# A change to a kernel

A Trainium2 kernel in Tile. Each change is traced through the code before it is run; then its result is given, and at the end why.

## The inputs

From the reference program:

~~~python
D_MODEL = 1024
BATCH = 1
SEQ = 128
DEPTH = 2
DEC_BATCH = 1
DEC_SEQ = 512
PAST_LEN = 128
GRID_W = 64
ATTN_BLOCK = 128
WINDOW = 128
SGU_CHUNK = 128
RET_CHUNK = 128
HEAD_DIM = 64
GROUP_WIDTH = D_MODEL // 4
A_HEADS = GROUP_WIDTH // HEAD_DIM
A_KV_HEADS = A_HEADS // 2
A_GROUP = A_HEADS // A_KV_HEADS
B_HEADS = 4
B_HEAD_DIM = GROUP_WIDTH // B_HEADS
C_HEADS = 4
C_HEAD_DIM = GROUP_WIDTH // C_HEADS
D_GROUPS = 4
D_GROUP_DIM = GROUP_WIDTH // D_GROUPS
POOL_WINDOWS = (2, 4, 8, 16)
D_FF = 2816
CONV_W = 3
ROPE_BASE = 10000.0
LN_EPS = 1e-5
NEG_INF = -1e30
SPLIT_SIZES = (GROUP_WIDTH, A_KV_HEADS * HEAD_DIM, A_KV_HEADS * HEAD_DIM,
               GROUP_WIDTH, GROUP_WIDTH,
               GROUP_WIDTH, GROUP_WIDTH, GROUP_WIDTH, GROUP_WIDTH, GROUP_WIDTH,
               GROUP_WIDTH)
IN_WIDTH = sum(SPLIT_SIZES)
kernel_name = "hybrid_prefix_diffusion_step"
F32 = jnp.float32
_first_inputs = setup_inputs
_narrow_inputs = setup_inputs
~~~

The reference program's inputs, by name, type and shape:

~~~text
x_prompt: float32 [1, 128, 1024]
x_sample: float32 [1, 512, 1024]
cache_attn_k: float32 [1, 2, 128, 2, 64]
cache_attn_v: float32 [1, 2, 128, 2, 64]
state_ret: float32 [1, 2, 2, 4, 64, 64]
c: float32 [1, 1024]
c_ctx: float32 [1024]
w_ada: float32 [2, 1024, 6144]
b_ada: float32 [2, 6144]
w_in: float32 [2, 1024, 2560]
w_out: float32 [2, 1024, 1024]
attn_sink: float32 [2, 4]
sgu_norm_w: float32 [2, 256]
sgu_norm_b: float32 [2, 256]
sgu_ws: float32 [2, 4, 128, 128]
sgu_bs: float32 [2, 4, 128]
ret_decay: float32 [2, 2, 4]
ret_gn_w: float32 [2, 2, 256]
pool_w: float32 [2, 4, 64, 64]
pool_scale: float32 [2, 256]
ffn_up: float32 [2, 1024, 5632]
ffn_conv_w: float32 [2, 3, 5632]
ffn_conv_b: float32 [2, 5632]
ffn_down: float32 [2, 2816, 1024]
ln_w: float32 [2, 2, 1024]
ln_b: float32 [2, 2, 1024]
~~~

## The kernel

This version passes the check below. Parts that the changes do not touch are left out, as marked.

~~~python
import math
from contextlib import ExitStack
import concourse.bass as bass
import concourse.tile as tile
from concourse import mybir
from concourse._compat import with_exitstack
F32 = mybir.dt.float32
F32R = mybir.dt.float32r
AF = mybir.ActivationFunctionType
ALU = mybir.AluOpType
AX = mybir.AxisListType
P = 128
D = 1024
KD = D // P
DEPTH = 2
NLAT = 512
DFF = 2816
KF = DFF // P
HD = 64
EPS = 1e-5
ALPHA = (2.0 * DEPTH) ** 0.25
SPLITS = (256, 128, 128, 256, 256, 256, 256, 256, 256, 256, 256)
OFFS = [sum(SPLITS[:i]) for i in range(len(SPLITS))]
O_QA, O_KA, O_VA, O_UB, O_VB, O_QC, O_KC, O_VC, O_GF, O_GB, O_PD = OFFS
POOL_WINDOWS = (2, 4, 8, 16)
W = 642
NT = 5
SPLIT_COL = 386
UW = 664
C_ID, C_BD, C_MASK, C_RELF, C_TRIF, C_RELB, C_TRIB = 0, 128, 256, 768, 896, 1024, 1152
C_IQ, C_KC, C_COS, C_SIN, C_PF = 1280, 1536, 1538, 2050, 2562
C_N = 2594
def tcol(t):
    return 0 if t == 0 else 130 + (t - 1) * P
def cond_of(t):
    return 0 if t == 0 else 1
def make_consts():
# ... lines 38 to 57 left out
    for p in range(P):
# ... lines 59 to 63 left out
        c[p, C_SIN:C_SIN + NLAT] = -s if (d % half) < 16 else s
    for g, win in enumerate(POOL_WINDOWS):
        n = P
        tt = np.arange(n)
        cnt = np.minimum(tt + win // 2, n) - np.maximum(tt - win // 2, 0)
        fac = (f32(win) / cnt.astype(f32)).astype(f32)
        rows = slice((g % 2) * HD, (g % 2) * HD + HD)
        b = C_PF + (g // 2) * 16
# ... lines 72 to 75 left out
def kernel_body(
    ctx, tc, x_prompt, x_sample, cache_k, cache_v, state_ret, c_lat, c_ctx,
    w_ada, b_ada, w_in, w_out, attn_sink, sgu_nw, sgu_nb, sgu_ws, sgu_bs, ret_decay, ret_gn_w,
    pool_w, pool_scale, ffn_up, ffn_conv_w, ffn_conv_b, ffn_down, ln_w, ln_b, consts,
    y_prompt, y_sample, new_k, new_v, new_s,
):
    nc = tc.nc
    V, S, G, T = nc.vector, nc.scalar, nc.gpsimd, nc.tensor
    load, side = nc.sync.dma_start, nc.gpsimd.dma_start
    NW, NU = 12, 23
    one = ctx.enter_context(tc.tile_pool(name="one", bufs=1))
    par = ctx.enter_context(tc.tile_pool(name="par", bufs=2))
    stg = ctx.enter_context(tc.tile_pool(name="stg", bufs=3))
    wp = ctx.enter_context(tc.tile_pool(name="wp", bufs=NW))
    up = ctx.enter_context(tc.tile_pool(name="up", bufs=NU))
    sm = ctx.enter_context(tc.tile_pool(name="sm", bufs=8))
    pp = ctx.enter_context(tc.tile_pool(name="pp", bufs=8, space=bass.MemoryType.PSUM))
    drm = ctx.enter_context(tc.tile_pool(name="drm", bufs=2, space=bass.MemoryType.DRAM))
    cnt = [0]
    def nm(p):
        cnt[0] += 1
        return f"{p}{cnt[0]}"
    def unit(shape, name="u"):
        u = up.tile([P, UW], F32, tag="u", name=nm(name))[:, 0:math.prod(shape[1:])]
        if len(shape) == 3:
            u = u.rearrange("p (a b) -> p a b", b=shape[2])
        elif len(shape) == 4:
            u = u.rearrange("p (a b c) -> p a b c", b=shape[2], c=shape[3])
        return u
    def small(n, name="s"):
        return sm.tile([P, n], F32, tag=f"s{n}", name=nm(name))
    def bank(n=512, name="m"):
        return pp.tile([P, 512], F32, tag="m", name=nm(name))[:, 0:n]
    ident = one.tile([P, P], F32, name="ident")
    bd = one.tile([P, P], F32, name="bd")
    epsb = one.tile([P, 1], F32, name="epsb")
    mhalf = one.tile([P, 4], F32, name="mhalf")
    zero = one.tile([P, 2 * KD], F32, name="zero")
    hh = one.tile([P, KD, W], F32R, name="hh")
    hl = one.tile([P, KD, W], F32R, name="hl")
    y8 = one.tile([P, KD, W], F32, name="y8")
    cs = one.tile([P, KD, 2], F32, name="cs")
    scT = one.tile([P, KD, 32], F32, name="scT")
# ... lines 119 to 125 left out
    class Cols:
        n = 2
        def __init__(self, src, c0, regroup=False):
            self.src, self.c0, self.regroup = src, c0, regroup
        def dma(self):
            self.st = stg.tile([P, KD, 256], F32, tag="st", name=nm("st"))
            load(out=self.st, in_=self.src[:, self.c0:self.c0 + 256].rearrange("(k p) c -> p k c", p=P))
        def view(self, u):
            if self.regroup:
                v = self.st.rearrange("p k (kv g d) -> p k kv g d", kv=2, g=2)[:, :, :, u, :]
                return v, (KD, P), lambda w: w.rearrange("p k (kv d) -> p k kv d", kv=2)
            return self.st[:, :, u * P:(u + 1) * P], (KD, P), None
    class Vals(Cols):
        def view(self, u):
            return self.st[:, 4 * u:4 * u + 4, :], (4, 256), None
    class Rows:
        def __init__(self, chunks):
            self.chunks, self.n = chunks, len(chunks) // 2
        def dma(self):
            self.st = stg.tile([P, 4, 512], F32, tag="st", name=nm("st"))
            for j, pieces in enumerate(self.chunks):
                for p0, p1, ap in pieces:
                    load(out=self.st[p0:p1, j, :], in_=ap)
        def view(self, u):
            return self.st[:, 2 * u:2 * u + 2, :], (2, 512), None
    class Later:
        n = 0
        def __init__(self, dma):
            self.dma = dma
    class AdaStage:
        n = 0
        def __init__(self, l, b, k):
            self.l, self.b, self.k = l, b, k
        def dma(self):
            self.st = stg.tile([P, 4, 512], F32, tag="st", name=nm("st"))
            wv = w_ada[self.l].rearrange("(p k) (j n) -> k p j n", k=KD, n=512)
            load(out=self.st, in_=wv[self.k][:, 4 * self.b:4 * self.b + 4, :])
    def split(view, shape, sub, eng):
        wh = wp.tile([P] + list(shape), F32R, tag="w", name=nm("wh"))
        wl = wp.tile([P] + list(shape), F32R, tag="w", name=nm("wl"))
        oh, of, ol = wh, wh.bitcast(F32), wl
        if sub is not None:
            oh, of, ol = sub(oh), sub(of), sub(ol)
        S.activation(out=oh, in_=view, func=AF.Copy)
        eng.tensor_tensor(out=ol, in0=view, in1=of, op=ALU.subtract)
        return wh, wl
    class Stream:
        NB = 3
        def __init__(self):
            self.stages, self.i_dma, self.i_split, self.u_split = [], 0, 0, 0
            self.ready, self.live = [], 0
            self.pool_share = self.clock = self.count = 0
        def add(self, *st):
            self.stages += st
        def start(self):
            while self.i_dma < min(self.NB, len(self.stages)):
                self._dma()
        def _dma(self):
            if self.i_dma < len(self.stages):
                st = self.stages[self.i_dma]
                st.dma()
                st.born = self.clock
                self.i_dma += 1
        def advance(self, limit=99, age=2):
            self.clock += 1
            while self.i_split < self.i_dma and limit > 0:
                st = self.stages[self.i_split]
                if isinstance(st, Later):
                    self.i_split += 1
                    self._dma()
                    continue
                if isinstance(st, AdaStage):
                    if self.clock - st.born < age:
                        break
                    ada_step(st)
                    self.i_split += 1
                    self._dma()
                    limit -= 1
                    continue
                if self.live >= NW // 2:
                    break
                self.count += 1
                eng = G if self.pool_share and self.count % self.pool_share == 0 else V
                self.ready.append(split(*st.view(self.u_split), eng))
                self.live += 1
                limit -= 1
                self.u_split += 1
                if self.u_split == st.n:
                    self.i_split += 1
                    self.u_split = 0
                    self._dma()
        def take(self):
            while not self.ready:
                self.advance(1, 0)
            return self.ready.pop(0)
        def free(self, n=1, limit=99):
            self.live -= n
            self.advance(limit)
    ws = Stream()
    class Ada:
        pass
    adas = {}
    def ada_new(l):
        a = Ada()
        a.modT = par.tile([P, 4, KD, 2], F32, tag="modT", name=nm("modT"))
        a.scratch = drm.tile([2, 2, D], F32, tag="gs", name=nm("gs"))
        adas[l] = a
    def ada_step(st):
        l, b, k = st.l, st.b, st.k
        if l not in adas:
            ada_new(l)
        a = adas[l]
        if k == 0:
            a.row = unit([P, 512], name="row")
            G.memset(a.row, 0.0)
            src = b_ada[l, 2048 * b:2048 * (b + 1)].rearrange("(j n) -> j n", n=512)
            for j in range(4):
                side(out=a.row[32 * j:32 * j + 2, :], in_=src[j].partition_broadcast(2))
            a.ps = bank(name="ada")
        for j in range(4):
            T.matmul(a.ps[32 * j:32 * j + 32, :], scT[:, k, :], st.st[:, j, :],
                     start=(k == 0), stop=(k == KD - 1), tile_position=(0, 32 * j))
        if k == KD - 1:
            V.tensor_tensor(out=a.row, in0=a.ps, in1=a.row, op=ALU.add)
            pending.append([2, lambda: ada_finish(a, b)])
    pending = []
    def flush(now=False):
        for p in list(pending):
            p[0] -= 1
            if now or p[0] <= 0:
                pending.remove(p)
                p[1]()
    def ada_finish(a, b):
        for gate, j0 in {0: [], 1: [(0, 0)], 2: [(1, 2)]}[b]:
            for jj in range(2):
                j = j0 + jj
                side(out=a.scratch[gate, :, jj * 512:(jj + 1) * 512], in_=a.row[32 * j:32 * j + 2, :])
        pt = bank(name="adaT")
        ptv = pt.rearrange("p (q j c) -> p q j c", q=4, j=4)
        for q in range(4):
            T.transpose(pt[:, q * P:(q + 1) * P], a.row[:, q * P:(q + 1) * P], ident)
        for j0, s in {0: [(0, 0), (2, 1)], 1: [(2, 2)], 2: [(0, 3)]}[b]:
            for jj in range(2):
                V.tensor_copy(out=a.modT[:, s, 4 * jj:4 * jj + 4, :], in_=ptv[:, :, j0 + jj, 0:2])
    def gate_tiles(a, gate, h):
        out = []
        for cnd in range(2):
            g = unit([P, 512], name="gate")
            side(out=g, in_=a.scratch[gate, cnd, h * 512:(h + 1) * 512].partition_broadcast(P))
            out.append(g)
        return out
    def params(l):
        rows = unit([P, P], name="prow")
        side(out=rows[0:16, :], in_=ln_w[l].rearrange("a (m p) -> (a m) p", p=P))
        side(out=rows[16:32, :], in_=ln_b[l].rearrange("a (m p) -> (a m) p", p=P))
        side(out=rows[32:34, :], in_=pool_scale[l].rearrange("(m p) -> m p", p=P))
        side(out=rows[34:38, :], in_=ret_gn_w[l].rearrange("a (m p) -> (a m) p", p=P))
        cr = unit([P, 2, P], name="crow")
        side(out=cr[0:88, 0, :], in_=ffn_conv_w[l, 0:2].rearrange("t (f p) -> (t f) p", p=P))
        side(out=cr[0:44, 1, :], in_=ffn_conv_w[l, 2].rearrange("(f p) -> f p", p=P))
        side(out=cr[44:88, 1, :], in_=ffn_conv_b[l].rearrange("(f p) -> f p", p=P))
        return rows, cr
    def params_tiles():
        return (par.tile([P, 38], F32, tag="prm", name=nm("prm")),
                par.tile([P, 4, 44], F32, tag="cwT", name=nm("cwT")))
    def params2(rc, prm, cwT):
        rows, cr = rc
        pt = bank(name="prT")
        T.transpose(pt[:, 0:38], rows[0:38, :], ident[0:38, 0:38])
        T.transpose(pt[:, 128:216], cr[0:88, 0, :], ident[0:88, 0:88])
        T.transpose(pt[:, 256:344], cr[0:88, 1, :], ident[0:88, 0:88])
        V.tensor_copy(out=prm, in_=pt[:, 0:38])
        V.tensor_copy(out=cwT[:, 0:2, :], in_=pt[:, 128:216].rearrange("p (t f) -> p t f", t=2))
        V.tensor_copy(out=cwT[:, 2:4, :], in_=pt[:, 256:344].rearrange("p (t f) -> p t f", t=2))
    def mods(a, prm_ln, which):
        sh, sc = a.modT[:, 2 * which], a.modT[:, 2 * which + 1]
        s = par.tile([P, KD, 2], F32, tag=f"ms{which}", name=nm("ms"))
        V.tensor_scalar(out=s, in0=sc, scalar1=1.0, scalar2=None, op0=ALU.add)
        if prm_ln is None:
            return s, sh
        w, bb = prm_ln
        bcol = par.tile([P, KD, 2], F32, tag=f"mb{which}", name=nm("mb"))
        V.tensor_tensor(out=bcol, in0=s, in1=bb.unsqueeze(2).to_broadcast([P, KD, 2]), op=ALU.mult)
        V.tensor_tensor(out=bcol, in0=bcol, in1=sh, op=ALU.add)
        V.tensor_tensor(out=s, in0=s, in1=w.unsqueeze(2).to_broadcast([P, KD, 2]), op=ALU.mult)
        return s, bcol
    def rstd_of(var, name="rs"):
        v = small(1, name + "v")
        V.tensor_scalar(out=v, in0=var, scalar1=EPS, scalar2=None, op0=ALU.add)
        r = small(1, name)
        G.tensor_tensor(out=r, in0=v, in1=mhalf[:, 0:1], op=ALU.pow)
        return r
    xs = {}
    res = {}
    stats = {}
    def load_res(src, h, only=None, dma=None):
        for t in range(NT) if only is None else (only,):
            x = unit([P, 512], name="xr")
            (dma or side)(out=x, in_=src(t)[:, h * 512:(h + 1) * 512])
            xs[t, h] = x
    def gated(t, ps, gates):
        tmp = unit([P, 512], name="rt")
        V.tensor_tensor(out=tmp, in0=ps, in1=gates[cond_of(t)], op=ALU.mult)
        return tmp
    def resid(t, h, ps, gates, scaled, tmp=None):
        x = xs[t, h]
        if tmp is None:
            tmp = gated(t, ps, gates)
        if scaled:
            V.tensor_tensor(out=x, in0=x, in1=tmp, op=ALU.add)
        else:
            V.scalar_tensor_tensor(out=x, in0=x, scalar=ALPHA, in1=tmp, op0=ALU.mult, op1=ALU.add)
        if h == 0:
            stats[t] = sm.tile([P, 2, 6], F32, tag="bn", name=nm("bn"))
        V.bn_stats(out=stats[t][:, h, :], in_=x)
    def moments(t):
        mv = small(2, "mv")
        V.bn_aggr(out=mv, in_=stats[t])
        v = small(1, "ve")
        V.tensor_scalar(out=v, in0=mv[:, 1:2], scalar1=EPS, scalar2=None, op0=ALU.add)
        r = small(1, "r")
        G.tensor_tensor(out=r, in0=v, in1=mhalf[:, 0:1], op=ALU.pow)
        return mv, r
    def norm(t):
        mv, r = moments(t)
        neg = small(1, "neg")
        V.tensor_scalar(out=neg, in0=mv[:, 0:1], scalar1=-1.0, scalar2=None, op0=ALU.mult)
        nb = small(1, "nb")
        G.tensor_tensor(out=nb, in0=neg, in1=r, op=ALU.mult)
        rn[t] = (r, nb)
    rn = {}
    def normalize(t):
        r, nb = rn.pop(t)
        for h in range(2):
            S.activation(out=xs[t, h], in_=xs[t, h], func=AF.Identity, scale=r, bias=nb)
    def norm_out(t, lnwb, dst):
        mv, r = moments(t)
        lw, lb = lnwb
        for h in range(2):
            x = xs.pop((t, h))
            V.scalar_tensor_tensor(out=x, in0=x, scalar=mv[:, 0:1], in1=lw[h], op0=ALU.subtract, op1=ALU.mult)
            V.scalar_tensor_tensor(out=x, in0=x, scalar=r, in1=lb[h], op0=ALU.mult, op1=ALU.add)
            load(out=dst(t)[:, h * 512:(h + 1) * 512], in_=x)
    def ln_bcast(l, i):
        out = []
        for src in (ln_w, ln_b):
            hs = []
            for h in range(2):
                u = unit([P, 512], name="lnb")
                side(out=u, in_=src[l, i, h * 512:(h + 1) * 512].partition_broadcast(P))
                hs.append(u)
            out.append(hs)
        return out
    def ln_scale(lnwb):
        for hs in lnwb:
            for u in hs:
                G.tensor_scalar(out=u, in0=u, scalar1=ALPHA, scalar2=None, op0=ALU.mult)
    def affine(t, h, lnwb, dst):
        lw, lb = lnwb
        x = xs.pop((t, h))
        G.tensor_tensor(out=x, in0=x, in1=lw[h], op=ALU.mult)
        G.tensor_tensor(out=x, in0=x, in1=lb[h], op=ALU.add)
        side(out=dst[t][:, h * 512:(h + 1) * 512], in_=x)
    def to_h(t, sb):
        s, b = sb
        c = cond_of(t)
        c0 = tcol(t)
        pts = []
        for half in range(2):
            pt = bank(name="hT")
            for q in range(4):
                T.transpose(pt[:, q * P:(q + 1) * P], xs[t, half][:, q * P:(q + 1) * P], ident)
            pts.append(pt)
        h32 = [unit([P, 4, P], name="h32") for _ in range(2)]
        for half in range(2):
# ... lines 401 to 407 left out
                    S.activation(out=dst, in_=src, func=AF.Identity, scale=s[:, m, c:c + 1], bias=b[:, m, c:c + 1])
            if half == 0:
                S.activation(out=hh[:, 0:4, c0:c0 + P], in_=h32[0], func=AF.Copy)
        V.tensor_tensor(out=hl[:, 0:4, c0:c0 + P], in0=h32[0], in1=hhf[:, 0:4, c0:c0 + P], op=ALU.subtract)
        V.tensor_copy(out=hh[:, 4:8, c0:c0 + P], in_=h32[1])
        V.tensor_tensor(out=hl[:, 4:8, c0:c0 + P], in0=h32[1], in1=hhf[:, 4:8, c0:c0 + P], op=ALU.subtract)
    GA, GB = (0, SPLIT_COL), (SPLIT_COL, W)
    def fm_mms(us, lo, hi):
        pss = [bank(hi - lo, name="fm") for _ in us]
        for k in range(KD):
            for (wh, wl), ps in zip(us, pss):
                T.matmul(ps, wh[:, k, :], hh[:, k, lo:hi], start=(k == 0), stop=False)
                T.matmul(ps, wl[:, k, :], hh[:, k, lo:hi], start=False, stop=False)
                T.matmul(ps, wh[:, k, :], hl[:, k, lo:hi], start=False, stop=(k == KD - 1))
        return pss
    def fm_mm(u, lo, hi):
        return fm_mms([u], lo, hi)[0]
    class Mix:
        pass
    def attn_setup(m, l):
# ... lines 428 to 433 left out
        m.sink = par.tile([P, 4], F32, tag="sink", name=nm("sink"))
# ... lines 435 to 439 left out
    def attn_setup2(m):
        pt = bank(P, name="ckT")
        T.transpose(pt, m.ck, ident)
        V.tensor_copy(out=m.ckT, in_=pt)
    def ret_setup(m, l):
# ... lines 445 to 448 left out
        dec = par.tile([P, 8], F32, tag="dec", name=nm("dec"))
        side(out=dec, in_=ret_decay[l].rearrange("a h -> (a h)").partition_broadcast(P))
        s0s = []
        for d in range(2):
            s0 = sm.tile([P, 2, HD], F32, tag="S", name=nm("S"), bufs=10)
            side(out=s0, in_=state_ret[0, l, d].rearrange("(p a) d e -> (a d) p e", a=2))
            s0s.append(s0)
        yield
        ab = small(8, "ab")
        V.tensor_scalar(out=ab, in0=dec, scalar1=-1.0, scalar2=None, op0=ALU.mult)
        V.tensor_tensor(out=ab, in0=ab, in1=dec, op=ALU.min)
        tt = small(8, "tt")
        S.activation(out=tt, in_=ab, func=AF.Exp)
# ... lines 462 to 474 left out
        lgb = par.tile([P, 8], F32, tag="lgb", name=nm("lgb"))
        V.tensor_scalar(out=lgb, in0=dec, scalar1=0.0, scalar2=None, op0=ALU.min)
        V.tensor_tensor(out=lgb, in0=lgb, in1=acc, op=ALU.subtract)
        lgp = par.tile([P, 4], F32, tag="lgp", name=nm("lgp"))
# ... lines 479 to 481 left out
        m.st = [{}, {}]
# ... lines 483 to 506 left out
        m.cd = par.tile([P, 4], F32, tag="cd", name=nm("cd"))
        S.activation(out=m.cd, in_=lgp, func=AF.Exp, scale=float(P))
        m.kd = par.tile([P, 8], F32, tag="kd", name=nm("kd"))
# ... lines 510 to 528 left out
    def pool_setup(m, l):
        m.pw = par.tile([P, 2, HD], F32, tag="pw", name=nm("pw"))
        side(out=m.pw, in_=pool_w[l].rearrange("(t a) c d -> (a c) t d", a=2))
        m.pf = par.tile([P, 2, 2, 8], F32, tag="pf", name=nm("pf"))
        side(out=m.pf, in_=consts[:, C_PF:C_PF + 32].rearrange("p (t e c) -> p t e c", t=2, e=2))
    SWAP = [(i + 16) % 32 for i in range(32)]
    def rope(m, raw):
        sw = unit([P, NLAT], name="sw")
        V.stream_shuffle(out=sw, in_=raw[:, 130:W], mask=SWAP)
        V.tensor_tensor(out=sw, in0=sw, in1=m.sin, op=ALU.mult)
        G.tensor_tensor(out=raw[:, 130:W], in0=raw[:, 130:W], in1=m.cos, op=ALU.mult)
        V.tensor_tensor(out=raw[:, 130:W], in0=raw[:, 130:W], in1=sw, op=ALU.add)
# ... lines 541 to 554 left out
    def attn_block(m, t):
        c0 = tcol(t)
# ... lines 557 to 565 left out
        for kv in range(2):
            r0 = kv * HD
            for g in range(2):
# ... lines 569 to 572 left out
                while i < nb:
                    kind, bt = blocks[i]
                    w = 2 if kind == "k" and t > 0 and i + 1 < nb and blocks[i + 1] == ("k", bt + 1) else 1
                    rhs = m.ckT[r0:r0 + HD, :] if kind == "c" else m.k[r0:r0 + HD, tcol(bt):tcol(bt) + w * P]
                    T.matmul(ps[:, i * P:(i + w) * P], q, rhs, start=True, stop=True, tile_position=(r0, 0))
                    i += w
                Pt = unit([P, n], name="P")
# ... lines 580 to 582 left out
                else:
                    V.tensor_tensor_reduce(out=Pt, in0=ps, in1=m.mask[:, moff:moff + n], scale=1.0, scalar=-3.0e38,
                                           op0=ALU.add, op1=ALU.max, accum_out=mx[:, h:h + 1])
                Ps.append(Pt)
            if kv == 0:
                yield
# ... lines 589 to 604 left out
        for kv in range(2):
            yield
            for b0 in range(0, nb, 2):
                bs_ = list(range(b0, min(b0 + 2, nb)))
                pt = bank(len(bs_) * 256, name="PT")
                for i, b in enumerate(bs_):
                    for g in range(2):
                        T.transpose(pt[:, (2 * i + g) * P:(2 * i + g + 1) * P],
                                    Ps[kv * 2 + g][:, b * P:(b + 1) * P], ident)
                PT = unit([P, len(bs_) * 256], name="PTs")
# ... lines 615 to 620 left out
        yield
        po = bank(256, name="po")
        for b in range(nb):
            kind, bt = blocks[b]
            for kv in range(2):
                vv = (m.cv if kind == "c" else m.v[:, bt, :])[:, kv * HD:(kv + 1) * HD]
                T.matmul(po[kv * HD:(kv + 1) * HD, :], vv, PTs[kv, b],
                         start=(b == 0), stop=(b == nb - 1), tile_position=(0, kv * HD))
        S.activation(out=y8[:, 0:2, c0:c0 + P], in_=po.rearrange("p (g q) -> p g q", g=2), func=AF.Copy)
    def tm_mm(t, units):
        ps = bank(256, name="tm")
        c0 = tcol(t)
        for k in range(KD):
            wh, wl = units[k // 4]
            T.matmul(ps, hh[:, k, c0:c0 + P], wh[:, k % 4, :], start=(k == 0), stop=False)
            T.matmul(ps, hh[:, k, c0:c0 + P], wl[:, k % 4, :], start=False, stop=False)
            T.matmul(ps, hl[:, k, c0:c0 + P], wh[:, k % 4, :], start=False, stop=(k == KD - 1))
        return ps
    def vb_out(m, t, ps):
        bn = sm.tile([P, 6], F32, tag="bn1", name=nm("bn1"))
        V.bn_stats(out=bn, in_=ps)
# ... lines 642 to 668 left out
    def sgu(m):
        for t0, n in ((0, 1), (1, 4)):
            for p in range(2):
                ps = bank(n * P, name="sg")
                for i in range(n):
                    for a in range(2):
                        h = 2 * p + a
                        T.matmul(ps[a * HD:(a + 1) * HD, i * P:(i + 1) * P], m.vn[t0 + i][:, h * HD:(h + 1) * HD],
                                 m.wsT[:, h, :], start=True, stop=True, tile_position=(0, a * HD))
                c0 = tcol(t0)
                V.tensor_tensor(out=y8[:, 2 + p, c0:c0 + n * P].rearrange("p (n i) -> p n i", n=n),
                                in0=ps.rearrange("p (n i) -> p n i", n=n),
                                in1=m.bs[:, p:p + 1, :].to_broadcast([P, n, P]), op=ALU.add)
    def sgu_gate(p, ps, lo, hi):
        for a, b in ((lo, min(hi, P)), (max(lo, 130), hi)):
            if a < b:
                V.tensor_tensor(out=y8[:, 2 + p, a:b], in0=ps[:, a - lo:b - lo], in1=y8[:, 2 + p, a:b], op=ALU.mult)
    def ret_step(m, d, t, kv):
        s1 = sm.tile([P, 2, HD], F32, tag="S", name=nm("S"), bufs=10)
        for p in range(2):
            V.scalar_tensor_tensor(out=s1[:, p, :], in0=m.st[d][t][:, p, :],
                                   scalar=m.cd[:, d * 2 + p:d * 2 + p + 1],
                                   in1=kv[:, p, :], op0=ALU.mult, op1=ALU.add)
        return s1
    def ret_states(m, l):
        kvp = {}
        prev = None
        def products(t, kt, dirs):
# ... lines 697 to 715 left out
            elif t > 1:
                kk = sm.tile([P, 2, HD], F32, tag="S", name=nm("KV"), bufs=10)
# ... lines 718 to 738 left out
        c0 = tcol(t)
# ... lines 740 to 776 left out
        on = unit([P, 2, 2, P], name="on")
# ... lines 778 to 790 left out
    def pool_in(ps_a, ps_b):
        x = unit([P, 664], name="px")
        for a, b in ((0, 8), (136, 144), (656, 664)):
            G.memset(x[:, a:b], 0.0)
        S.activation(out=x[:, 8:136], in_=ps_a[:, 0:P], func=AF.Copy)
        S.activation(out=x[:, 144:400], in_=ps_a[:, 130:386], func=AF.Copy)
        S.activation(out=x[:, 400:656], in_=ps_b, func=AF.Copy)
        return x
    def pool_mix(m, prm, pt, x):
        n = 664
        lo, hi = 1, n
        s = unit([P, n], name="p2")
        G.tensor_tensor(out=s[:, 1:n], in0=x[:, 0:n - 1], in1=x[:, 1:n], op=ALU.add)
        levels = {2: s}
        for w, sh in ((4, 1), (8, 2), (16, 4)):
            if w > POOL_WINDOWS[2 * pt + 1]:
                break
            lo, hi = lo + sh, hi - sh
            s2 = unit([P, n], name=f"p{w}")
            prev = levels[w // 2]
            G.tensor_tensor(out=s2[:, lo:hi], in0=prev[:, lo - sh:hi - sh], in1=prev[:, lo + sh:hi + sh], op=ALU.add)
            levels[w] = s2
        y = unit([P, n], name="py")
# ... lines 814 to 824 left out
        yield
        while m.scored < NT:
            yield
        for c, k, yo in ((8, P, 0), (144, NLAT, 130)):
            ps = bank(k, name="pp")
            for a in range(2):
                r = slice(a * HD, (a + 1) * HD)
                T.matmul(ps[r, :], m.pw[r, pt, :], y[r, c:c + k], start=True, stop=True,
                         tile_position=(a * HD, a * HD))
            S.activation(out=y8[:, 6 + pt, yo:yo + k], in_=ps, func=AF.Copy, scale=prm[:, 32 + pt:33 + pt])
    lanes, late = [], []
    def lane(*gens):
        lanes.append(list(gens))
    def tick():
        flush()
        if late:
            late.pop(0)()
        for ln in list(lanes):
            while ln:
                try:
                    next(ln[0])
                    break
                except StopIteration:
                    ln.pop(0)
                    if ln:
                        continue
                    break
            if not ln:
                lanes.remove(ln)
    def mixers(l, m, prm):
# ... lines 855 to 857 left out
        raws = [y8[:, 0, :], y8[:, 1, :], unit([P, W], name="k"), unit([P, W], name="v")]
        us = [ws.take(), ws.take()]
        pss = fm_mms(us, *GA)
        for i in range(4):
            if i > 1:
                us.append(ws.take())
                pss.append(fm_mm(us[i], *GA))
            S.activation(out=raws[i][:, 0:SPLIT_COL], in_=pss[i], func=AF.Copy)
            yield "start"
            ws.advance()
        attn_setup2(m)
        lane(ret_setup(m, l))
        for i in range(4):
            ps = fm_mm(us[i], *GB)
            S.activation(out=raws[i][:, SPLIT_COL:W], in_=ps, func=AF.Copy)
            if i < 3:
# ... lines 874 to 877 left out
        def keep(o):
            u = ws.take()
            ps = fm_mm(u, *GA)
            S.activation(out=o[:, 0:SPLIT_COL], in_=ps, func=AF.Copy)
            tick()
            ps = fm_mm(u, *GB)
            V.tensor_copy(out=o[:, SPLIT_COL:W], in_=ps)
            ws.free()
            tick()
            return o
        def vals(fn):
            u2 = [ws.take(), ws.take()]
            for t in range(NT):
                fn(m, t, tm_mm(t, u2))
                if t == NT - 1:
                    ws.free(2)
                tick()
        m.kc = [y8[:, 6, :], y8[:, 7, :]]
        u = ws.take()
        ps = fm_mm(u, *GA)
        S.activation(out=m.kc[0][:, 0:SPLIT_COL], in_=ps, func=AF.Copy)
        tick()
        ps = fm_mm(u, *GB)
# ... lines 901 to 906 left out
        ps = fm_mm(u, *GA)
# ... lines 908 to 910 left out
        ps = fm_mm(u, *GB)
# ... lines 912 to 950 left out
        for p in range(2):
            sgu_gate(p, pa[p], *GA)
        while lanes:
            tick()
        y_split(0)
# ... lines 956 to 961 left out
    def y_split(t):
        c = slice(tcol(t), tcol(t) + P)
        S.activation(out=hh[:, :, c], in_=y8[:, :, c], func=AF.Copy)
        V.tensor_tensor(out=hl[:, :, c], in0=y8[:, :, c], in1=hhf[:, :, c], op=ALU.subtract)
    def conv_a(cwT, f, ps):
        n = SPLIT_COL
        o = unit([P, W], name="cv")
        S.activation(out=o[:, 0:n], in_=ps, func=AF.Identity, scale=cwT[:, 1, f:f + 1], bias=cwT[:, 3, f:f + 1])
        V.scalar_tensor_tensor(out=o[:, 1:n], in0=ps[:, 0:n - 1], scalar=cwT[:, 0, f:f + 1], in1=o[:, 1:n],
                               op0=ALU.mult, op1=ALU.add)
        V.scalar_tensor_tensor(out=o[:, 0:n - 1], in0=ps[:, 1:n], scalar=cwT[:, 2, f:f + 1], in1=o[:, 0:n - 1],
                               op0=ALU.mult, op1=ALU.add)
        bnd = small(1, "bnd")
        V.tensor_scalar(out=bnd, in0=ps[:, n - 1:n], scalar1=cwT[:, 0, f:f + 1], scalar2=cwT[:, 3, f:f + 1],
                        op0=ALU.mult, op1=ALU.add)
        return o, bnd
    def conv_b(cwT, f, ps, o, bnd):
        n = W - SPLIT_COL
        ob = o[:, SPLIT_COL:W]
        S.activation(out=ob[:, 1:n], in_=ps[:, 1:n], func=AF.Identity, scale=cwT[:, 1, f:f + 1], bias=cwT[:, 3, f:f + 1])
        V.scalar_tensor_tensor(out=ob[:, 0:1], in0=ps[:, 0:1], scalar=cwT[:, 1, f:f + 1], in1=bnd,
                               op0=ALU.mult, op1=ALU.add)
        V.scalar_tensor_tensor(out=ob[:, 1:n], in0=ps[:, 0:n - 1], scalar=cwT[:, 0, f:f + 1], in1=ob[:, 1:n],
                               op0=ALU.mult, op1=ALU.add)
        V.scalar_tensor_tensor(out=o[:, SPLIT_COL - 1:W - 1], in0=ps, scalar=cwT[:, 2, f:f + 1],
                               in1=o[:, SPLIT_COL - 1:W - 1], op0=ALU.mult, op1=ALU.add)
    def wout_chunk(l, k, h):
        c = slice(h * 512, h * 512 + 512)
        if k >= 2:
            return [(0, P, w_out[l, k * P:(k + 1) * P, c])]
        return [(kv * HD, kv * HD + HD, w_out[l, kv * P + k * HD:kv * P + (k + 1) * HD, c]) for kv in range(2)]
    for k in range(KD):
        ws.add(AdaStage(0, 0, k))
    def x_rest():
        for t in (3, 4):
            load_res(x_in, 0, t, load)
            load_res(x_in, 1, t, load)
    for l in range(DEPTH):
        win = w_in[l]
        fill = [AdaStage(0, b, k) for b in (1, 2) for k in range(KD)] if l == 0 else []
        for st, n in ((Cols(win, O_QA, True), 0), (Cols(win, O_KA), 0), (Cols(win, O_KC), 0), (Vals(win, O_VC), 1),
                      (Cols(win, O_QC), 2), (Cols(win, O_GF), 2), (Cols(win, O_GB), 3), (Cols(win, O_PD), 3),
                      (Vals(win, O_VB), 3), (Cols(win, O_UB), 2)):
            ws.add(st)
            if l == 0 and st.c0 == O_KA:
                ws.add(Later(x_rest))
            ws.add(*fill[:n])
            fill = fill[n:]
        for h in range(2):
            for k0 in (0, 4):
                ws.add(Rows([wout_chunk(l, k, h) for k in range(k0, k0 + 4)]))
        fill = [AdaStage(l + 1, b, k) for b in range(3) for k in range(KD)] if l + 1 < DEPTH else []
        for fp in range(KF // 2):
            ws.add(Cols(ffn_up[l], fp * 256), *fill[:1])
            ws.add(Cols(ffn_up[l], DFF + fp * 256), *fill[1:2 if fp else 3])
            fill = fill[2 if fp else 3:]
        ws.add(*fill)
        for h in range(2):
            for k0 in range(0, KF, 4):
                ws.add(Rows([[(0, P, ffn_down[l, k * P:(k + 1) * P, h * 512:h * 512 + 512])]
                             for k in range(k0, min(k0 + 4, KF))]))
    def x_in(t):
        return x_prompt[0] if t == 0 else x_sample[0, (t - 1) * P:t * P, :]
    def y_out(t):
        return y_prompt[0] if t == 0 else y_sample[0, (t - 1) * P:t * P, :]
    def x_fm(t):
        for h in range(2):
            pt = bank(name="xT")
            for q in range(4):
                T.transpose(pt[:, q * P:(q + 1) * P], xs[t, h][:, q * P:(q + 1) * P], ident)
            dst = y8[:, 4 * h:4 * h + 4, tcol(t):tcol(t) + P]
            if h == 0:
                V.tensor_copy(out=dst, in_=pt.rearrange("p (q c) -> p q c", q=4))
            else:
                S.activation(out=dst, in_=pt.rearrange("p (q c) -> p q c", q=4), func=AF.Copy)
    def h_first(segs, between=None):
        prev = None
        for k in list(range(KD)) + [None]:
            if k is not None:
                for c, a, b in segs:
                    sc_, sh_ = sb[0][:, k, c:c + 1], sb[1][:, k, c:c + 1]
                    S.activation(out=hh[:, k, a:b], in_=y8[:, k, a:b], func=AF.Identity, scale=sc_, bias=sh_)
                    (V, G)[k % 2].tensor_scalar(out=y8[:, k, a:b], in0=y8[:, k, a:b], scalar1=sc_, scalar2=sh_,
                                                op0=ALU.mult, op1=ALU.add)
            if prev is not None:
                for c, a, b in segs:
                    V.tensor_tensor(out=hl[:, prev, a:b], in0=y8[:, prev, a:b], in1=hhf[:, prev, a:b],
                                    op=ALU.subtract)
            prev = k
            if between:
                between(k)
    load(out=cs[:, :, 0], in_=c_ctx.rearrange("(p k) -> p k", k=KD))
    load(out=cs[:, :, 1], in_=c_lat[0].rearrange("(p k) -> p k", k=KD))
    side(out=ident, in_=consts[:, C_ID:C_ID + P])
    for t in range(3):
        load_res(x_in, 0, t, load)
        load_res(x_in, 1, t, load)
    ws.start()
    S.activation(out=scT[:, :, 0:2], in_=cs, func=AF.Silu)
    for t in range(3):
        ws.advance(1, 0)
        x_fm(t)
    ws.advance(KD - 3, 0)
    rc = params(0)
    flush(True)
    sb = mods(adas[0], None, 0)
    ws.advance(1)
    h_first(((0, 0, P), (1, 130, SPLIT_COL)), lambda k: ws.advance(1) if k in (3, 7) else None)
    prm, cwT = params_tiles()
    late += [lambda: (x_fm(3), x_fm(4)), lambda: h_first(((1, SPLIT_COL, W),)), lambda: params2(rc, prm, cwT)]
    side(out=bd, in_=consts[:, C_BD:C_BD + P])
    for l in range(DEPTH):
        m = Mix()
        for i, _ in enumerate(mixers(l, m, prm)):
            if i and late:
                late.pop(0)()
        xd = drm.tile([NT, P, D], F32, tag="xd", name=nm("xd"))
        src = x_in if l == 0 else (lambda t, x=xd_prev: x[t])
        gates = [gate_tiles(adas[l], 0, 0)]
        load_res(src, 0)
        gates.append(gate_tiles(adas[l], 0, 1))
        load_res(src, 1)
        lnb = ln_bcast(l, 0)
        for h in range(2):
            if h == 1:
                sf = mods(adas[l], (prm[:, 0:8], prm[:, 16:24]), 1)
                ln_scale(lnb)
            us = [ws.take() for _ in range(4)]
            for t in range(NT):
                c0 = tcol(t)
                if h == 0 and 0 < t < NT - 1:
                    y_split(t + 1)
                ps = bank(name="wo")
                for k in range(KD):
                    wh, wl = us[k // 2]
                    T.matmul(ps, hh[:, k, c0:c0 + P], wh[:, k % 2, :], start=(k == 0), stop=False)
                    T.matmul(ps, hh[:, k, c0:c0 + P], wl[:, k % 2, :], start=False, stop=False)
                    T.matmul(ps, hl[:, k, c0:c0 + P], wh[:, k % 2, :], start=False, stop=(k == KD - 1))
                    if h == 0 and t == NT - 1 and k % 2 == 1:
                        ws.free()
                    if h == 1 and k == 1:
                        if t > 1:
                            to_h(t - 2, sf)
# ... lines 1105 to 1113 left out
        LAG = 3
        act, outs, queue = [], {}, []
        nu = 2 * KF
        order = []
        for fp in range(KF // 2):
            order += [(0, 2 * fp), (0, 2 * fp + 1), (1, 2 * fp), (1, 2 * fp + 1)]
        def act_split(k, a, b):
            S.activation(out=hh[:, k % KD, a:b], in_=act[k][:, a:b], func=AF.Copy)
            V.tensor_tensor(out=hl[:, k % KD, a:b], in0=act[k][:, a:b], in1=hhf[:, k % KD, a:b], op=ALU.subtract)
        def finish_b(item, then=None):
# ... lines 1124 to 1129 left out
            if br == 1:
                a, g = outs.pop((0, f)), outs.pop((1, f))
                S.activation(out=a, in_=a, func=AF.Silu)
                dst = y8[:, f - KF + KD, :] if f >= KF - KD else unit([P, W], name="act")
                G.tensor_tensor(out=dst, in0=a, in1=g, op=ALU.mult)
                act.append(dst)
            ws.free()
            flush()
        for i, (br, f) in enumerate(order):
            u = ws.take()
            ps = fm_mm(u, *GA)
            for _ in range(0 if i == 0 else 1 if i < 3 else 2):
                if late:
                    late.pop(0)()
            o, bnd = conv_a(cwT, br * KF + f, ps)
            queue.append(((br, f), u, o, bnd))
            if len(queue) > LAG:
                finish_b(queue.pop(0))
        EARLY = 4
        def early_rest():
            for j in range(EARLY):
                act_split(j, SPLIT_COL, W)
        for j in range(EARLY):
            act_split(j, 0, P)
            act_split(j, 130, SPLIT_COL)
            if queue:
                finish_b(queue.pop(0), early_rest if len(queue) == 0 else None)
        nxt = l + 1 < DEPTH
        gates = gate_tiles(adas[l], 1, 0)
        load_res(lambda t: xd[t], 0)
        if nxt:
            rc = params(l + 1)
            sb = mods(adas[l + 1], (prm[:, 8:16], prm[:, 24:32]), 0)
        xd_prev = drm.tile([NT, P, D], F32, tag="xd", name=nm("xd"))
        TAIL, FIRST = 8, 2
        steps = [(h, k) for h in range(2) for k in range(KF)]
        def prep(i):
            if i < len(steps):
                k = steps[i][1]
                act_split(k, 0, P)
                act_split(k, 130, W)
        AHEAD, done = 6, EARLY
        us = {}
        def dmm(ps, t, k):
            c0 = tcol(t)
            wh, wl = us[k // 2]
            s_ = k % KD
            T.matmul(ps, hh[:, s_, c0:c0 + P], wh[:, k % 2, :], start=(k == 0), stop=False)
            T.matmul(ps, hh[:, s_, c0:c0 + P], wl[:, k % 2, :], start=False, stop=False)
            T.matmul(ps, hl[:, s_, c0:c0 + P], wh[:, k % 2, :], start=False, stop=(k == KF - 1))
        for h in range(2):
            pss = [bank(name="dn") for _ in range(NT)]
            us = {}
            cut = KF if h == 0 else KF - TAIL
            for k in range(KF):
                if k % 2 == 0:
                    us[k // 2] = ws.take()
                if k >= cut or k < FIRST - 1:
                    continue
                if k == FIRST - 1:
                    for ts in (range(3), range(3, NT)):
# ... lines 1191 to 1193 left out
                else:
                    for t in range(NT):
                        dmm(pss[t], t, k)
                if h == 0 and k == KF - 1:
                    tmps = [gated(t, pss[t], gates) for t in range(2)] + [None] * 3
                if k % 2 == 1:
                    ws.free()
                while done < min(len(steps), h * KF + k + 1 + AHEAD):
                    prep(done)
                    done += 1
                if h == 1 and owed:
                    owed.pop(0)()
                if h == 1 and k == 7 and nxt:
                    prm2, cwT2 = params_tiles()
                    params2(rc, prm2, cwT2)
                if h == 1 and k == 9:
                    gates = gate_tiles(adas[l], 1, 1)
                    load_res(lambda t, x=xd: x[t], 1)
                if h == 1 and k == 11:
                    lnb = ln_bcast(l, 1)
                if h == 1 and k == cut - 1 and nxt:
                    ln_scale(lnb)
            while h == 1 and done < len(steps):
                prep(done)
                done += 1
            if h == 0:
                owed = [lambda t=t, ps=pss[t], g=gates, x=tmps[t]: resid(t, 0, ps, g, True, x) for t in range(NT)]
                owed.pop(0)()
                owed.pop(0)()
# ... lines 1223 to 1242 left out
_INS = ['x_prompt', 'x_sample', 'cache_attn_k', 'cache_attn_v', 'state_ret', 'c', 'c_ctx',
# ... lines 1244 to 1246 left out
_OUTS = [(1, P, D), (1, NLAT, D), (1, DEPTH, P, 2, HD), (1, DEPTH, P, 2, HD), (1, DEPTH, 2, 4, HD, HD)]
def kernel(**inputs):
# ... lines 1249 to 1256 left out
    for name, a in feeds:
        a = _np.ascontiguousarray(a)
        arrays[f"in_{name}_dram"] = a
        args.append(nc.dram_tensor(f"in_{name}_dram", a.shape, _mybir.dt.from_np(a.dtype), kind="ExternalInput").ap())
    for i, shape in enumerate(_OUTS):
        args.append(nc.dram_tensor(f"out_{i}_dram", shape, F32, kind="ExternalOutput").ap())
# ... lines 1263 to 1267 left out
~~~

## The check

Each version is built for the chip and then run in the instruction-level simulator with its race detector on. The run must end, and the outputs must be finite and agree with the reference within bounds. A version can fail by a data race, a semaphore race, a deadlock, NaN or inf, wrong values, a read of memory that it has not written, or a refusal by the build. The simulator fills memory that was never written with NaN and refuses most reads of bytes that still belong to an earlier tile. Tile gives a tile its slot at its first write; tiles of one tag take their slots in the order in which the code first writes them, while other ready work may be reordered; a deadlock over slots is found when the kernel is built. The race detector takes semaphore waits and drains, with what follows from them, as order. Queue order serves between TensorE's matmuls and transposes, except in the row-tile case below; on another engine it does not order a compute instruction's write after an earlier compute instruction's read, whatever the distance. It also counts as data races, when nothing orders them, two engines on one PSUM bank and 32-partition quadrant, reads included; two matmuls from different row tiles of one tiling mode into one bank and quadrant; and two Pool instructions in which different Q7 cores both read or both write the same 16 partitions, the cores being counted from each operand's start partition. A wait on an engine's compute instruction covers its earlier compute instructions. Most reads of SBUF or PSUM bytes last written under another tensor's name are refused, padding included.

## Change 1, to the kernel above

~~~diff
--- before.py
+++ after.py
@@ -85,7 +85,7 @@
     NW, NU = 12, 23
     one = ctx.enter_context(tc.tile_pool(name="one", bufs=1))
     par = ctx.enter_context(tc.tile_pool(name="par", bufs=2))
-    stg = ctx.enter_context(tc.tile_pool(name="stg", bufs=3))
+    stg = ctx.enter_context(tc.tile_pool(name="stg", bufs=2))
     wp = ctx.enter_context(tc.tile_pool(name="wp", bufs=NW))
     up = ctx.enter_context(tc.tile_pool(name="up", bufs=NU))
     sm = ctx.enter_context(tc.tile_pool(name="sm", bufs=8))
@@ -149,7 +149,6 @@
         def view(self, u):
             return self.st[:, 2 * u:2 * u + 2, :], (2, 512), None
     class Later:
-        n = 0
         def __init__(self, dma):
             self.dma = dma
     class AdaStage:
@@ -157,7 +156,8 @@
         def __init__(self, l, b, k):
             self.l, self.b, self.k = l, b, k
         def dma(self):
-            self.st = stg.tile([P, 4, 512], F32, tag="st", name=nm("st"))
+            tag = "ad" if (self.l, self.b) != (0, 0) or self.k % 3 == 0 else "st"
+            self.st = stg.tile([P, 4, 512], F32, tag=tag, name=nm("st"), bufs=1 if tag == "ad" else 2)
             wv = w_ada[self.l].rearrange("(p k) (j n) -> k p j n", k=KD, n=512)
             load(out=self.st, in_=wv[self.k][:, 4 * self.b:4 * self.b + 4, :])
     def split(view, shape, sub, eng):
@@ -169,41 +169,24 @@
         S.activation(out=oh, in_=view, func=AF.Copy)
         eng.tensor_tensor(out=ol, in0=view, in1=of, op=ALU.subtract)
         return wh, wl
+    pe = [0]
     class Stream:
-        NB = 3
         def __init__(self):
-            self.stages, self.i_dma, self.i_split, self.u_split = [], 0, 0, 0
+            self.stages, self.there, self.u_split = [], [], 0
             self.ready, self.live = [], 0
-            self.pool_share = self.clock = self.count = 0
+            self.pool_share = self.count = 0
         def add(self, *st):
             self.stages += st
-        def start(self):
-            while self.i_dma < min(self.NB, len(self.stages)):
-                self._dma()
-        def _dma(self):
-            if self.i_dma < len(self.stages):
-                st = self.stages[self.i_dma]
+        def dma(self):
+            while self.stages and isinstance(self.stages[0], Later):
+                self.stages.pop(0).dma()
+            if self.stages:
+                st = self.stages.pop(0)
                 st.dma()
-                st.born = self.clock
-                self.i_dma += 1
-        def advance(self, limit=99, age=2):
-            self.clock += 1
-            while self.i_split < self.i_dma and limit > 0:
-                st = self.stages[self.i_split]
-                if isinstance(st, Later):
-                    self.i_split += 1
-                    self._dma()
-                    continue
-                if isinstance(st, AdaStage):
-                    if self.clock - st.born < age:
-                        break
-                    ada_step(st)
-                    self.i_split += 1
-                    self._dma()
-                    limit -= 1
-                    continue
-                if self.live >= NW // 2:
-                    break
+                self.there.append(st)
+        def advance(self, limit=99):
+            while self.there and limit > 0 and self.live < NW // 2:
+                st = self.there[0]
                 self.count += 1
                 eng = G if self.pool_share and self.count % self.pool_share == 0 else V
                 self.ready.append(split(*st.view(self.u_split), eng))
@@ -211,17 +194,35 @@
                 limit -= 1
                 self.u_split += 1
                 if self.u_split == st.n:
-                    self.i_split += 1
+                    self.there.pop(0)
                     self.u_split = 0
-                    self._dma()
+                    self.dma()
         def take(self):
             while not self.ready:
-                self.advance(1, 0)
+                self.advance(1)
             return self.ready.pop(0)
         def free(self, n=1, limit=99):
             self.live -= n
             self.advance(limit)
-    ws = Stream()
+            ap.pump()
+    class AdaPump:
+        AGE, REST = 14000, 6000
+        def __init__(self):
+            self.stages, self.cur, self.mark = [], None, 0
+        def pump(self, now=False):
+            if self.cur is not None:
+                if now or pe[0] - self.mark >= self.AGE:
+                    ada_step(self.cur)
+                    self.cur, self.mark = None, pe[0]
+            elif self.stages and (now or pe[0] - self.mark >= self.REST):
+                self.cur, self.mark = self.stages.pop(0), pe[0]
+                self.cur.dma()
+        def until(self, l, b):
+            while (self.stages and (self.stages[0].l, self.stages[0].b) <= (l, b)) or \
+                    (self.cur is not None and (self.cur.l, self.cur.b) <= (l, b)):
+                self.pump(True)
+            flush(True)
+    ws, ap = Stream(), AdaPump()
     class Ada:
         pass
     adas = {}
@@ -236,12 +237,13 @@
             ada_new(l)
         a = adas[l]
         if k == 0:
-            a.row = unit([P, 512], name="row")
+            a.ps = bank(name="ada")
+        if k == KD - 3:
+            a.row = one.tile([P, 512], F32, tag="row", name=nm("row"))
             G.memset(a.row, 0.0)
             src = b_ada[l, 2048 * b:2048 * (b + 1)].rearrange("(j n) -> j n", n=512)
             for j in range(4):
                 side(out=a.row[32 * j:32 * j + 2, :], in_=src[j].partition_broadcast(2))
-            a.ps = bank(name="ada")
         for j in range(4):
             T.matmul(a.ps[32 * j:32 * j + 32, :], scT[:, k, :], st.st[:, j, :],
                      start=(k == 0), stop=(k == KD - 1), tile_position=(0, 32 * j))
@@ -414,6 +416,7 @@
     GA, GB = (0, SPLIT_COL), (SPLIT_COL, W)
     def fm_mms(us, lo, hi):
         pss = [bank(hi - lo, name="fm") for _ in us]
+        pe[0] += len(us) * 3 * KD * (hi - lo)
         for k in range(KD):
             for (wh, wl), ps in zip(us, pss):
                 T.matmul(ps, wh[:, k, :], hh[:, k, lo:hi], start=(k == 0), stop=False)
@@ -629,6 +632,7 @@
         S.activation(out=y8[:, 0:2, c0:c0 + P], in_=po.rearrange("p (g q) -> p g q", g=2), func=AF.Copy)
     def tm_mm(t, units):
         ps = bank(256, name="tm")
+        pe[0] += 3 * KD * 256
         c0 = tcol(t)
         for k in range(KD):
             wh, wl = units[k // 4]
@@ -837,6 +841,7 @@
         lanes.append(list(gens))
     def tick():
         flush()
+        ap.pump()
         if late:
             late.pop(0)()
         for ln in list(lanes):
@@ -990,36 +995,28 @@
         if k >= 2:
             return [(0, P, w_out[l, k * P:(k + 1) * P, c])]
         return [(kv * HD, kv * HD + HD, w_out[l, kv * P + k * HD:kv * P + (k + 1) * HD, c]) for kv in range(2)]
-    for k in range(KD):
-        ws.add(AdaStage(0, 0, k))
     def x_rest():
         for t in (3, 4):
             load_res(x_in, 0, t, load)
             load_res(x_in, 1, t, load)
     for l in range(DEPTH):
         win = w_in[l]
-        fill = [AdaStage(0, b, k) for b in (1, 2) for k in range(KD)] if l == 0 else []
-        for st, n in ((Cols(win, O_QA, True), 0), (Cols(win, O_KA), 0), (Cols(win, O_KC), 0), (Vals(win, O_VC), 1),
-                      (Cols(win, O_QC), 2), (Cols(win, O_GF), 2), (Cols(win, O_GB), 3), (Cols(win, O_PD), 3),
-                      (Vals(win, O_VB), 3), (Cols(win, O_UB), 2)):
-            ws.add(st)
-            if l == 0 and st.c0 == O_KA:
-                ws.add(Later(x_rest))
-            ws.add(*fill[:n])
-            fill = fill[n:]
+        ws.add(Cols(win, O_QA, True), Cols(win, O_KA))
+        if l == 0:
+            ws.add(Later(x_rest))
+        ws.add(Cols(win, O_KC), Vals(win, O_VC), Cols(win, O_QC), Cols(win, O_GF), Cols(win, O_GB),
+               Cols(win, O_PD), Vals(win, O_VB), Cols(win, O_UB))
         for h in range(2):
             for k0 in (0, 4):
                 ws.add(Rows([wout_chunk(l, k, h) for k in range(k0, k0 + 4)]))
-        fill = [AdaStage(l + 1, b, k) for b in range(3) for k in range(KD)] if l + 1 < DEPTH else []
         for fp in range(KF // 2):
-            ws.add(Cols(ffn_up[l], fp * 256), *fill[:1])
-            ws.add(Cols(ffn_up[l], DFF + fp * 256), *fill[1:2 if fp else 3])
-            fill = fill[2 if fp else 3:]
-        ws.add(*fill)
+            ws.add(Cols(ffn_up[l], fp * 256), Cols(ffn_up[l], DFF + fp * 256))
         for h in range(2):
             for k0 in range(0, KF, 4):
                 ws.add(Rows([[(0, P, ffn_down[l, k * P:(k + 1) * P, h * 512:h * 512 + 512])]
                              for k in range(k0, min(k0 + 4, KF))]))
+        for b in range(3):
+            ap.stages += [AdaStage(l, b, k) for k in range(KD)]
     def x_in(t):
         return x_prompt[0] if t == 0 else x_sample[0, (t - 1) * P:t * P, :]
     def y_out(t):
@@ -1056,12 +1053,18 @@
     for t in range(3):
         load_res(x_in, 0, t, load)
         load_res(x_in, 1, t, load)
-    ws.start()
+    first, ap.stages = ap.stages[:KD], ap.stages[KD:]
+    for st in first[:3]:
+        st.dma()
     S.activation(out=scT[:, :, 0:2], in_=cs, func=AF.Silu)
-    for t in range(3):
-        ws.advance(1, 0)
-        x_fm(t)
-    ws.advance(KD - 3, 0)
+    for k in range(KD):
+        ada_step(first[k])
+        if k < KD - 3:
+            first[k + 3].dma()
+        elif k % 3:
+            ws.dma()
+        if k < 3:
+            x_fm(k)
     rc = params(0)
     flush(True)
     sb = mods(adas[0], None, 0)
@@ -1077,6 +1080,7 @@
                 late.pop(0)()
         xd = drm.tile([NT, P, D], F32, tag="xd", name=nm("xd"))
         src = x_in if l == 0 else (lambda t, x=xd_prev: x[t])
+        ap.until(l, 1)
         gates = [gate_tiles(adas[l], 0, 0)]
         load_res(src, 0)
         gates.append(gate_tiles(adas[l], 0, 1))
@@ -1084,6 +1088,7 @@
         lnb = ln_bcast(l, 0)
         for h in range(2):
             if h == 1:
+                ap.until(l, 2)
                 sf = mods(adas[l], (prm[:, 0:8], prm[:, 16:24]), 1)
                 ln_scale(lnb)
             us = [ws.take() for _ in range(4)]
@@ -1159,6 +1164,7 @@
         load_res(lambda t: xd[t], 0)
         if nxt:
             rc = params(l + 1)
+            ap.until(l + 1, 2)
             sb = mods(adas[l + 1], (prm[:, 8:16], prm[:, 24:32]), 0)
         xd_prev = drm.tile([NT, P, D], F32, tag="xd", name=nm("xd"))
         TAIL, FIRST = 8, 2
~~~

### Trace

1. The hunks in order.
 - `stg` goes from 3 to 2 default slots.
 - `Later` loses `n`.
 - `AdaStage.dma` takes tag "ad" (1 slot) or "st" (2 slots).
 - `Stream` loses `NB`, `start`, the clock and the ada branch. It gains `there` and `dma`.
 - `AdaPump` is new, paced by `pe[0]`; `free` and `tick` call it, and `until` forces it.
 - `a.row` moves from `up` to `one`, tag "row", written first at k = 5.
 - `fm_mms` and `tm_mm` count `pe`.
 - Stage lists are split between `ws` and `ap`.
 - The prologue runs the first eight ada stages by hand.
 - `ap.until` stands before the gates, before `sf` and before the next layer's `sb`.

2. Prologue slots. The tags are "ad" for k = 0, 3, 6 and "st" for 1, 2, 4, 5, 7.
 - Before the loop 0(ad), 1(st), 2(st) are loaded. After step 0, `first[3].dma()` takes "ad", whose reader is step 0. After step 1, stage 4 takes slot 1's place. After step 2, stage 5 takes stage 2's.
 - After step 3, stage 6 takes "ad". After step 4, stage 7 takes "st".
 - At k = 5 (5 % 3 = 2), `ws.dma()` loads QA into stage 5's place. At k = 6 nothing is loaded. At k = 7, KA takes stage 7's place.
 - Each load follows, in code, the matmuls that free its slot. No cycle over slots arises here.

3. Stream refill. Could a third "st" tile be wanted while two are unread? `there` holds QA and KA. `self.dma()` runs only after `self.there.pop(0)`, when every split of the popped stage has been emitted. So at most two unread stages exist.
 - Last trip: the final `Rows` has two chunks, n = 1, and is popped after one split. `dma` on an empty list does nothing.
 - `take` would spin in Python only with `there` empty or `live` at 6. The stages supply exactly the units that earlier code took, and the live limit `NW // 2` is unchanged.

4. `x_rest`. Are `xs[3, h]` and `xs[4, h]` present before `x_fm(3)`? `ws.advance(1)` before `h_first` gives QA's first split. The call at k = 3 gives the second, pops QA, and `dma` sees `Later` first, calls `x_rest`, then loads KC. `late` with `x_fm(3)` runs afterwards, in the mixers. The names exist and the DMA writes precede the reads.

5. First ada result. Step k = 5 allocates `a.row`, memsets all 128 x 512, then DMAs rows 32j and 32j+1. k = 7 adds `a.ps` and appends `ada_finish(a, 0)`. `flush(True)` stands before `sb = mods(adas[0], None, 0)`. Slots 0 and 1 of `modT` are written by b = 0, so the reads are covered. The memset covers the padding rows that the transposes read.

6. Reuse of `row`. `ada_finish` looks up `a.row` when it runs, not when it is queued. Could the next b's k = 5 replace it first? `until` loops `self.pump(True)` with no flush inside, so a call spanning one b's k = 7 and the next b's k = 5 would do so.
 - `until(0, 1)`: only b = 1 satisfies the comparison, since b = 0 was finished by hand. The loop ends at k = 7 and `flush(True)` follows.
 - `until(0, 2)`: only b = 2 remains, and b = 1 is already flushed.
 - `until(1, 2)` covers three b values, so the number already stepped decides this.

7. Count for layer 1. One FFN item adds 24 x 386 = 9264, and, from the GB half in the partly unseen `finish_b`, 24 x 256 = 6144, together 15408. `order` has 44 items. With `AGE` 14000 and `REST` 6000, odd pumps load and even pumps step. Pump 41, at the last item, loads the twenty-first stage. The three drains add about 6144 each, 18432 at the third, so it is stepped there. About 21 of 24 are done.
 - `until(1, 2)` then runs b = 2, k = 5, 6, 7. The finish for b = 1 was queued near pump 32, and `finish_b` flushes every item. The hazard of step 6 is not reached.
 - If the unseen GB line were spelled without `fm_mm`, `pe` would grow by only 9264 an item. That line is left out and is not guessed at.

8. In the mixers, sixteen projection units give about 247k and ten `tm_mm` calls 61k, at most about 15 stages of 20000. b = 1 may finish there. Five further steps then separate its k = 7 from b = 2's k = 5, with many `tick` flushes between.

9. Readers of the modulation. Gate 0 comes from b = 1, read after `until(l, 1)`. `sf` uses slots 2 and 3, from b = 1 and b = 2, read after `until(l, 2)`. Gate 1 comes from b = 2 and is read in the FFN tail. `sb` of layer 1 uses slots 0 and 1 after `until(1, 2)`. In layer 1 the `until` calls find nothing left.

10. The "ad" slot when forced. `pump(True)` alternates `ada_step` and `dma`; each load follows its predecessor's four matmuls in code. The load may hold the sync queue, but of the loads those matmuls depend only on earlier ones. No later load is needed to free it.

11. PSUM. `a.ps` now stays open over a longer stretch, across `wo` matmuls reached through `ws.free`. It has its own bank, and the Trainium skill's PSUM page states that `first_mm` clears only its bank and written quadrants, so other groups keep their bits. Its four writes go to separate 32-partition quadrants. During `dn`, with five `pss` banks, no ada bank is open because `until(1, 2)` closed it. In the printed lines of the mixers one long-held bank already existed in the old interleaving.

12. Space. `stg` stays at three slots of 8 KiB: two "st", one "ad". `row` adds 512 x 4 = 2048 bytes, and `up` keeps 23 slots. The large printed tiles are 61632 (`hh`, `hl`, `y8`), 61088 (`up`), 49152 (`wp`) and 24576 (`stg`), 196448 in all, below the roughly 208 KiB the skill's SBUF page gives. `par`, `sm` and the small tiles of `one` come on top, with parts left out, so the total cannot be formed.

13. Weighing. No printed line yields a fault. The riskiest new access is the single `row` slot with its late lookup in `ada_finish`. It is closed by `flush()` in `finish_b` and `tick`, together with the pacing that leaves only b = 2 for `until(1, 2)`. The residual doubt is the 2 KiB of space and the unseen lines. The forecast is that the version will pass.

Verdict before the run: it passes the check (chance of passing: 73 in 100).

### Result

The version passed the check.

## Why change 1 passed

A near version deadlocked:

~~~text
DeadlockException: Deadlock detected!
Tile wh935_7001 (needed by I-7003, InstActivation from kernel.py::169) is waiting for a slot of tag 'w' of pool 'wp' (bufs=12); all of that tag's slots are held by wh911_6723, wh913_6765, wh916_6812, wh918_6854, wh921_6901, wh925_6947, wl912_6724, wl914_6766, wl917_6813, wl919_6855, wl922_6902, wl926_6948.
Tile dn934_6970 (needed by I-6992, InstMatmult from kernel.py::1183) is waiting for a slot of tag 'm' of pool 'pp' (bufs=8); all of that tag's slots are held by ada820_5786, dn895_6455, dn896_6456, dn897_6457, dn930_6966, dn931_6967, dn932_6968, dn933_6969.
[cut]
~~~

From that version to this one:

~~~diff
--- before.py
+++ after.py
@@ -240,5 +240,5 @@
             a.ps = bank(name="ada")
         if k == KD - 3:
-            a.row = unit([P, 512], name="row")
+            a.row = one.tile([P, 512], F32, tag="row", name=nm("row"))
             G.memset(a.row, 0.0)
             src = b_ada[l, 2048 * b:2048 * (b + 1)].rearrange("(j n) -> j n", n=512)
@@ -1165,5 +1165,5 @@
         if nxt:
             rc = params(l + 1)
-            ap.until(l + 1, 0)
+            ap.until(l + 1, 2)
             sb = mods(adas[l + 1], (prm[:, 8:16], prm[:, 24:32]), 0)
         xd_prev = drm.tile([NT, P, D], F32, tag="xd", name=nm("xd"))
~~~

The easiest break was over the eight `pp` banks. At h = 1 the down-projection asks for five `dn` banks while three of the h = 0 banks still await their residual: `owed` has five entries, and only two `owed.pop(0)()` calls run before h = 1. Five plus three is eight, all of `bufs=8`, so no ada bank may stay open there.

`ap.until(l + 1, 2)` ensures that. By the pacing, 21 of layer 1's 24 stages are stepped when the FFN items end, so b = 2 has its bank open after k = 4. `dmm` adds nothing to `pe[0]`, so no pump in the down-projection can load another stage. `until` forces k = 5, 6 and 7, and `flush(True)` runs `ada_finish`.

The near version wrote `ap.until(l + 1, 0)`, which finds b = 0 done and leaves b = 2 open. Its message shows the result: ada820, dn895 to dn897 and dn930 to dn933 hold all eight slots and dn934 waits. The slot count comes from the code and the message. The message is cut, so why the three waiting residuals could not run first is not shown. The other differing line, the `row` slot, does not appear in the printed message.

On a chip. No chip run of this version is shown, and a pass in the simulator leaves that open.

The trace in hindsight. Step 11 decided the outcome: "no ada bank is open because `until(1,2)` closed it". It counted only "five `pss` banks" and left out the three held over from h = 0, which make the total exactly eight. Step 7 supplied the other half, 21 of 24 stages, so b = 2's bank is open at that point; its count rested on the GB half of `finish_b`, which is left out. Step 13 ranked the `row` slot as riskiest, while the near run shows the bank was. The pass settles the space doubt of step 12, for the build, and the `row` reuse of steps 6 to 8, for the simulator.

To carry over. When a paced background accumulation keeps a PSUM bank open, count the banks at the tightest later phase, including those held over from the previous pass, and find the line that closes the accumulation before it. Check also whether that phase advances the counter that paces it.
